# A change to a kernel

A Trainium2 kernel in Tile for eight cores. Each change is traced through the code before it is run; then its result is given, and at the end why.

## The inputs

From the reference program:

~~~python
D_MODEL = 1024
BATCH = 1
SEQ = 1024
DEPTH = 1
MIX_WIDTH = D_MODEL
HGRN_WIDTH = MIX_WIDTH // 2
CONV_WIDTH = MIX_WIDTH - HGRN_WIDTH
HGRN_HEAD_DIM = 128
HGRN_HEADS = HGRN_WIDTH // HGRN_HEAD_DIM
CONV_GROUPS = 4
CONV_GROUP_DIM = CONV_WIDTH // CONV_GROUPS
CONV_TAPS = 3
CHUNK = 64
IN_COLS = 4 * HGRN_WIDTH + 3 * CONV_WIDTH
PEER_HEADS = 8
PEER_NKEYS = 128
PEER_EXPERTS = PEER_NKEYS * PEER_NKEYS
PEER_QDIM = 256
PEER_HALF = PEER_QDIM // 2
PEER_TOPK = 16
TOKEN_BLOCK = 128
EPS = 1e-6
kernel_name = "hymba_hgrn2_shortconv_peer_adaln"
_drawn_inputs = setup_float32
def setup_float32(seed: int = 0) -> dict:
    key = jax.random.key(0)
    ks = jax.random.split(key, 17)
    f32 = jnp.float32
    D = D_MODEL
    return {
        "x": jax.random.normal(ks[0], (BATCH, SEQ, D), f32),
        "c": jax.random.normal(ks[1], (BATCH, D), f32),
        "w_ada": jax.random.normal(ks[2], (DEPTH, D, 6 * D), f32) * (0.5 * D ** -0.5),
        "b_ada": jax.random.normal(ks[3], (DEPTH, 6 * D), f32) * 0.02,
        "norm1_w": 1.0 + 0.02 * jax.random.normal(ks[4], (DEPTH, D), f32),
        "w_in": jax.random.normal(ks[5], (DEPTH, D, IN_COLS), f32) * D ** -0.5,
        "hgrn_lb_logits": jax.random.normal(ks[6], (DEPTH + 1, HGRN_WIDTH), f32) * 0.5,
        "hgrn_onorm_w": 1.0 + 0.02 * jax.random.normal(ks[7], (DEPTH, HGRN_WIDTH), f32),
        "conv_w": jax.random.normal(ks[8], (DEPTH, CONV_TAPS, CONV_WIDTH), f32) * CONV_TAPS ** -0.5,
        "conv_onorm_w": 1.0 + 0.02 * jax.random.normal(ks[9], (DEPTH, CONV_WIDTH), f32),
        "w_out": jax.random.normal(ks[10], (DEPTH, MIX_WIDTH, D), f32) * MIX_WIDTH ** -0.5,
        "norm2_w": 1.0 + 0.02 * jax.random.normal(ks[11], (DEPTH, D), f32),
        "peer_w_query": jax.random.normal(ks[12], (DEPTH, D, PEER_HEADS * PEER_QDIM), f32) * D ** -0.5,
        "peer_sub_keys": jax.random.normal(ks[13], (DEPTH, PEER_HEADS, 2, PEER_NKEYS, PEER_HALF), f32) * PEER_HALF ** -0.5,
        "peer_u": jax.random.normal(ks[14], (DEPTH, PEER_EXPERTS, D), f32) * D ** -0.5,
        "peer_v": jax.random.normal(ks[15], (DEPTH, PEER_EXPERTS, D), f32),
        "final_norm_w": 1.0 + 0.02 * jax.random.normal(ks[16], (D,), f32),
    }
def setup_float32(seed=0):
    import zlib
    import numpy as np
    out = dict(_drawn_inputs(seed))
    spreads = {}
    factors = {'norm1_w': 3.2,
     'hgrn_onorm_w': 51.003,
     'conv_onorm_w': 117.301,
     'final_norm_w': 26.598,
     'norm2_w': 22.288}
    for name, (base, spread) in spreads.items():
        noise = np.random.default_rng([zlib.crc32(name.encode()), seed]).standard_normal(out[name].shape)
        drawn = base * np.exp(spread * noise) if base else spread * noise
        out[name] = __import__('jax').numpy.asarray(drawn.astype(out[name].dtype))
    for name, factor in factors.items():
        out[name] = (out[name] * factor).astype(out[name].dtype)
    return out
def setup_inputs():
    return {k: jnp.asarray(v).astype(jnp.bfloat16) for k, v in setup_float32(0).items()}
~~~

## The kernel

This version passes the check below. Parts that the changes do not touch are left out, as marked.

~~~python
from contextlib import ExitStack
from concourse import mybir, bass
BF = mybir.dt.bfloat16
F32 = mybir.dt.float32
I32 = mybir.dt.int32
U16 = mybir.dt.uint16
ALU = mybir.AluOpType
ACT = mybir.ActivationFunctionType
AX = mybir.AxisListType
RG = [list(range(8))]
EPS = 1e-6
def input_shard_spec():
# ... lines 13 to 24 left out
def after(tc, later, earlier, sync=False):
    cls = mybir.DependencyClass.Sync if sync else mybir.DependencyClass.NoSync
    tc.add_manual_dep(later.ins, earlier.ins.name, mybir.DependencyInfo(cls, mybir.DependencyReason.DATA), reason="order")
def exchange(tc, out, in_, pattern, rearrange=False):
    with tc.collective(replica_groups=RG, shared_outs=[out], sems=1) as cc:
        (sem,) = cc.sems
        kw = {"rearrange": pattern} if rearrange else {"repeat": pattern}
        inc = cc.remote_dma_broadcast_einops(out, in_, remote_sem=sem, **kw)
        cc.wait_inc(sem, inc, acquire=[out])
AG = "R p f -> S p R f"
A2A = "R p S f -> S p R f"
def kernel(tc, ins, outs):
    nc = tc.nc
    V, S, G, T = nc.vector, nc.scalar, nc.gpsimd, nc.tensor
    pid = nc.partition_id()
    head = pid // 2
    half = pid % 2
    slot = pid * half
    def act(out, in_, f, **kw):
        return S.activation(out, in_, f, **kw)
    P = tc.sbuf_pool(name="persist", bufs=1)
    PS = tc.psum_pool(name="ps", bufs=1)
    with P as per, PS as psp, ExitStack() as regions:
        EN = mybir.EngineType
        regions.enter_context(tc.manual_schedule(engines={EN.PE, EN.DVE, EN.Activation, EN.Pool}))
        def bank(dt=F32, shape=(128, 512), tag="A", bufs=5):
            return psp.tile(list(shape), dt, name="bk" + tag, tag=tag, bufs=bufs)
        def tbank(shape, dt):
            return psp.tile(list(shape), dt, name="tb", tag="T", bufs=3)
        identf = per.tile([128, 128], F32, name="identf")
        ident = per.tile([128, 128], BF, name="ident")
        ones = per.tile([128, 128], BF, name="ones")
        onesf = per.tile([128, 128], F32, name="onesf")
# ... lines 58 to 63 left out
        G.affine_select(out=identf[:], in_=onesf[:], pattern=[[-1, 128]], compare_op=ALU.is_equal,
                        fill=0.0, base=0, channel_multiplier=1)
        G.affine_select(out=ident[:], in_=ones[:], pattern=[[-1, 128]], compare_op=ALU.is_equal,
                        fill=0.0, base=0, channel_multiplier=1)
# ... lines 68 to 73 left out
        def rsqrt(out, in_, col):
            act(out, in_, ACT.Ln, bias=epst[:, col:col + 1])
            act(out, out, ACT.Exp, scale=-0.5)
        UT = [per.tile([128, 8, 128], BF, name=f"UT{e}", tag=f"uv{e}") for e in range(16)]
        wq = per.tile([128, 8, 256], BF, name="wq")
        keysT = per.tile([128, 2, 128], BF, name="keysT")
        vT1 = per.tile([128, 20], F32, name="vT1")
        vT = per.tile([128, 21], F32, name="vT")
        modA = per.tile([128, 8, 2], F32, name="modA")
        modB = per.tile([128, 8, 4], F32, name="modB")
        a2 = per.tile([128, 8], F32, name="a2")
        g2bc = per.tile([128, 1024], F32, name="g2bc")
        fwg = per.tile([128, 256], F32, name="fwg")
# ... lines 87 to 96 stand in the diff
            xo = fr.tile([128, 1024], BF, name="xo")
            keys = fr.tile([128, 2, 128], BF, name="keys")
            wout = fr.tile([128, 8, 1024], BF, name="wout")
            r128 = lambda ap: ap.rearrange("o (r c) -> (o r) c", c=128)
            wa = ins["w_ada"][0].rearrange("(k p) n -> p k n", p=128)
            S.dma_start(out=vec1[0:8, :], in_=r128(ins["c"][:, :]))
# ... lines 103 to 109 left out
            vecB = fr.tile([4, 128], BF, name="vecB")
# ... lines 111 to 114 left out
            def paced(out, in_, depth):
                d = nc.sync.dma_start(out=out, in_=in_)
                if len(queue) >= depth:
                    after(tc, d, queue[-depth], sync=True)
                queue.append(d)
                return d
            def late_loads(gate):
                for b in (1, 2, 0, 5, 6, 4, 3):
                    src = ins["w_in"][0, :, bass.ds(head * 128 + 512 * b, 128)]
                    d = nc.sync.dma_start(out=win[:, :, b, :], in_=src.rearrange("(k p) c -> p k c", p=128))
                    after(tc, d, gate, sync=True)
                    queue.append(d)
                    if b == 0:
                        for lo_, n_, v_ in small:
                            nc.sync.dma_start(out=vecs[lo_:lo_ + n_, :], in_=v_)
# ... lines 130 to 151 stand in the diff
            cact = fr.tile([128, 8], BF, name="cact")
            ce = fr.tile([128, 8], F32, name="ce")
            act(ce[:], vT1[:, 0:8], ACT.Exp, scale=-1.0)
# ... lines 155 to 161 stand in the diff
                        T.matmul(mp[:, n:n + 1], lhsT=w[:, k, n * 128:(n + 1) * 128], rhs=cact[:, k:k + 1],
# ... lines 163 to 174 stand in the diff
            def sumsq(t):
                if t % 2 == 0:
                    act(junk[:], xh[:, t, :], ACT.Square, accum_out=ss[:, t:t + 1])
                else:
                    V.scalar_tensor_tensor(junk2[:], xh[:, t, :], 1.0, xh[:, t, :], op0=ALU.mult, op1=ALU.mult, accum_out=ss[:, t:t + 1])
            def scales(t):
                rsqrt(rs[:, t:t + 1], ss[:, t:t + 1], 0)
                V.tensor_scalar(dg[:, t, :], identf[:], rs[:, t:t + 1], 32.0, op0=ALU.mult, op1=ALU.mult)
# ... lines 183 to 189 stand in the diff
            sumsq(1)
            scales(0)
            sumsq(2)
            scales(1)
            sumsq(3)
            scales(2)
            scales(3)
            a1 = fr.tile([128, 8], F32, name="a1")
# ... lines 198 to 276 stand in the diff
                    T.matmul(pv[:, t * 128:(t + 1) * 128], lhsT=hT[:, k, t * 128:(t + 1) * 128], rhs=win[:, k, 2, :],
# ... lines 278 to 304 stand in the diff
                for t in range(4):
                    T.transpose(tk[:, t, :], src[:, t * 128:(t + 1) * 128], ident[:])
                V.tensor_copy(dst[:], tk[:])
                return dst
            tv = tbank([128, 21], BF)
            T.transpose(tv[:], vecs[:], ident[0:21, 0:21])
            V.tensor_copy(vT[:], tv[:])
            won = fr.tile([128, 2], F32, name="won")
            r128f = float(128.0 ** 0.5)
# ... lines 314 to 442 stand in the diff
            def mix(yr, kb, first):
                for d in range(8):
                    for h in range(4):
# ... lines 446 to 454 stand in the diff
                if d % 2:
                    act(sq2[:, d - 1:d + 1, :], x1T[:, d - 1:d + 1, :], ACT.Square)
            pss = psp.tile([128, 128], F32, name="pss", tag="A", bufs=5)
            for d in range(8):
                T.matmul(pss[:], lhsT=ones[:], rhs=sq2[:, d, :], start=(d == 0), stop=(d == 7))
                if d < 5:
                    V.tensor_scalar(x1a[:, d, :], x1T[:, d, :], a2[:, d:d + 1], None, op0=ALU.mult)
                else:
                    act(x1a[:, d, :], x1T[:, d, :], ACT.Copy, scale=a2[:, d:d + 1])
            r2 = fr.tile([128, 128], F32, name="r2")
            rsqrt(r2[:], pss[:], 0)
            z2 = zx[:, 1].rearrange("p d (s t) -> p s d t", s=2)
# ... lines 467 to 473 stand in the diff
                T.transpose(tpk[:, j, :], keys[:, j, :], ident[:])
# ... lines 475 to 485 stand in the diff
                    T.matmul(pw[:, k2 * 128:(k2 + 1) * 128], lhsT=selc[:, c].rearrange("p a b -> p (a b)"), rhs=dgw[:, 2 * c + k2, :],
                             start=(c == 0), stop=(c == 3))
            S.copy(fwg[:], pw[:])
            for q in range(2):
                pb2 = bank()
                for j in range(4):
                    T.matmul(pb2[:, j * 128:(j + 1) * 128], lhsT=onesf[:], rhs=dgg[:, 4 * q + j, :], start=True, stop=True)
                S.copy(g2bc[:, q * 512:(q + 1) * 512], pb2[:])
            x1r = fr.tile([128, 1024], F32, name="x1r", tag="kt")
            scr = nc.dram_tensor("x1scr", [128, 1024], F32)
            for q in range(2):
                px1 = bank()
                for j in range(4):
# ... lines 499 to 528 stand in the diff
                    V.tensor_mul(w, w, Gr[s][:, :, :, 16 * q:16 * q + 16])
            with tc.sbuf_pool(name="route", bufs=1, reuse_waits="tile") as rt:
                qT = rt.tile([128, 2, 8, 2, 64], BF, name="qT", tag="ohj", bufs=2)
                sp = rt.tile([128, 16, 128], F32, name="sp")
                for s in range(2):
                    for z in range(2):
                        pq_ = bank()
                        for k in range(8):
                            T.matmul(pq_[:], lhsT=wq[:, k, z * 128:(z + 1) * 128], rhs=hrhs(s, k), start=(k == 0), stop=(k == 7))
                        S.copy(qT[:, z, :, s, :], pq_[:].rearrange("p (r t) -> p r t", r=8))
                for q in range(4):
                    psr = bank()
                    for j in range(4):
                        r, z = 2 * q + j // 2, j % 2
# ... lines 543 to 549 stand in the diff
                    V.match_replace(sp[:, hp, :], tv16[:, hp, 0:8], sp[:, hp, :], -3.0e38)
                    V.max(tv16[:, hp, 8:16], sp[:, hp, :])
                ki = rt.tile([128, 16, 16], I32, name="ki")
# ... lines 553 to 603 left out
                pT = rt.tile([128, 3, 128, 2], BF, name="pT")
                tp3 = tbank([128, 3, 128], BF)
                for j in range(3):
# ... lines 607 to 612 stand in the diff
                for s in range(2):
                    for b in range(4):
                        tb = slice(s * 64 + b * 16, s * 64 + b * 16 + 16)
                        idx = [pT[:, n, tb, :].unsqueeze(2).to_broadcast([128, 16, 64, 2]) for n in range(3)]
                        ohi = rt.tile([128, 16, 128], BF, name="ohi", tag="ohi", bufs=2)
# ... lines 618 to 621 left out
                        for q in range(4):
# ... lines 623 to 626 left out
                            dst = Gs[s][:, :, :, t0:t0 + 4].rearrange("p c i t -> p t (c i)")
# ... lines 628 to 641 left out
            with tc.sbuf_pool(name="outp", bufs=1, reuse_waits="tile") as ot:
# ... lines 643 to 672 left out
                for q in range(8):
# ... lines 674 to 690 left out
                    with tc.collective(replica_groups=RG, shared_outs=[part], sems=1) as cc:
                        (sem,) = cc.sems
                        inc = cc.remote_dma_broadcast_einops(part, snd[:], remote_sem=sem,
                                                             rearrange="R (S t) (c f) -> S (t c) R f", sizes=dict(c=4))
                        cc.wait_inc(sem, inc, acquire=[part])
                gather_sum(3, high)
                norm_out()
~~~

## The check

Each version is built for the chip and then run in the instruction-level simulator with its race detector on. The run must end, and the outputs must be finite and agree with the reference within bounds. A version can fail by a data race, a semaphore race, a deadlock, NaN or inf, wrong values, a read of memory that it has not written, or a refusal by the build. The simulator fills memory that was never written with NaN and refuses most reads of bytes that still belong to an earlier tile. Tile gives a tile its slot at its first write; tiles of one tag take their slots in the order in which the code first writes them, while other ready work may be reordered; a deadlock over slots is found when the kernel is built.

## Change 1, to the kernel above

~~~diff
--- before.py
+++ after.py
@@ -87,10 +87,12 @@
         blk = per.tile([128, 128], F32, name="blk")
         x1T = per.tile([128, 8, 128], F32, name="x1T")
         h2T = per.tile([128, 2, 8, 64], BF, name="h2T")
+        hAt = per.tile([128, 2, 8, 512], BF, name="hAt")
+        hA = [hAt[:, s] for s in range(2)]
         with tc.sbuf_pool(name="front", bufs=1) as fr:
             vec1 = fr.tile([20, 128], BF, name="vec1")
             vecs = fr.tile([21, 128], BF, name="vecs")
-            wadaA = fr.tile([128, 8, 256], BF, name="wadaA")
+            wadaA = fr.tile([128, 8, 256], BF, name="wadaA", tag="wA")
             wadaB = fr.tile([128, 8, 512], BF, name="wadaB", tag="wb")
             xh = fr.tile([128, 4, 1024], BF, name="xh", tag="xh")
             win = fr.tile([128, 8, 7, 128], BF, name="win")
@@ -130,22 +132,38 @@
                         nc.sync.dma_start(out=vecB[:], in_=r128(ins["b_ada"][:, bass.ds(2048 + pid * 512, 512)]))
                 for q in range(4):
                     paced(wadaB[:, 2 * q:2 * q + 2, :], wa[:, 2 * q:2 * q + 2, bass.ds(2048 + pid * 512, 512)], 4)
-                wo = ins["w_out"][0].rearrange("(k p) d -> p k d", p=128)
-                for q in range(8):
-                    paced(wout[:, q, :], wo[:, q, :], 4)
-            def last_loads(gate):
-                for s in range(2):
-                    d = paced(xo[64 * s:64 * s + 64, :], ins["x"][0, bass.ds(pid * 64 + 512 * s, 64), :], 3)
-                    after(tc, d, gate, sync=True)
-                ustage = []
-                for e in range(16):
-                    u = fr.tile([128, 1024], BF, name="ust", tag="ust", bufs=5)
+            ustage = []
+            def load_table(n):
+                for e in range(len(ustage), n):
+                    u = fr.tile([128, 1024], BF, name="ust", tag="ust", bufs=6)
                     paced(u[:], ins["peer_u"][0, e * 128:(e + 1) * 128, :], 3)
                     ustage.append(u)
-                    if e == 7:
-                        paced(wq[:], ins["peer_w_query"][0].rearrange("(k p) n -> p k n", p=128), 3)
-                        paced(keys[:], ins["peer_sub_keys"][0, 0].rearrange("z n k -> n z k"), 3)
-                return ustage
+            def gated_load(gate, out, in_):
+                after(tc, paced(out, in_, 3), gate, sync=True)
+            wo = ins["w_out"][0].rearrange("(k p) d -> p k d", p=128)
+            scanm = fr.tile([128, 8, 64], F32, name="scanm")
+            V.memset(scanm[:], 1.0)
+            V.memset(scanm[:, :, 0:1], 0.0)
+            sg9 = fr.tile([128, 9, 128], BF, name="sg9")
+            ug = fr.tile([128, 9, 4], BF, name="ug")
+            V.memset(sg9[:, 0, :], 0.0)
+            V.memset(ug[:, 0, :], 0.0)
+            bcum = fr.tile([128, 9], F32, name="bcum")
+            V.memset(bcum[:, 0:1], 0.0)
+            cmask = fr.tile([128, 64], F32, name="cmask")
+            for z in range(2):
+                G.affine_select(out=cmask[64 * z:64 * z + 64, :], in_=onesf[64 * z:64 * z + 64, 0:64], pattern=[[1, 64]],
+                                compare_op=ALU.is_ge, fill=0.0, base=0, channel_multiplier=-1)
+            kt = fr.tile([128, 4, 8, 64], BF, name="kt", tag="kt")
+            G.memset(kt[:], 0.0)
+            sc = fr.tile([128, 4, 128], BF, name="sc")
+            G.memset(sc[:], 0.0)
+            selc = fr.tile([128, 4, 32, 4], F32, name="selc")
+            G.memset(selc[:], 0.0)
+            for c in range(4):
+                G.memset(selc[:, c, :, c:c + 1], 32.0)
+            G.affine_select(out=blk[:], in_=onesf[:], pattern=[[-4, 32], [0, 4]], compare_op=ALU.is_ge, fill=0.0, base=0, channel_multiplier=1)
+            G.affine_select(out=blk[:], in_=blk[:], pattern=[[4, 32], [0, 4]], compare_op=ALU.is_ge, fill=0.0, base=3, channel_multiplier=-1)
             tv1 = tbank([128, 20], BF)
             T.transpose(tv1[:], vec1[:], ident[0:20, 0:20])
             V.tensor_copy(vT1[:], tv1[:])
@@ -155,7 +173,7 @@
             V.tensor_scalar(ce[:], ce[:], 1.0, None, op0=ALU.add)
             V.reciprocal(ce[:], ce[:])
             V.tensor_mul(cact[:], ce[:], vT1[:, 0:8])
-            def modulation(w, cols, bias, out):
+            def modulation(w, cols, bias):
                 mp = bank(shape=(128, cols), tag="T", bufs=3)
                 for n in range(cols):
                     for k in range(8):
@@ -163,12 +181,18 @@
                                  start=(k == 0), stop=(k == 7))
                 mine = fr.tile([128, cols], F32, name=f"mine{cols}")
                 gate = V.tensor_add(mine[:], mp[:], bias)
-                exchange(tc, out, mine[:], AG)
-                return gate
+                return mine, gate
+            lbd = fr.tile([128, 2], F32, name="lbd")
+            V.tensor_sub(lbd[:, 0:1], vT1[:, 19:20], vT1[:, 18:19])
+            V.tensor_sub(lbd[:, 1:2], vT1[:, 18:19], vT1[:, 19:20])
+            act(lbd[:, 0:2], lbd[:, 0:2], ACT.Exp)
+            V.tensor_scalar(lbd[:, 0:2], lbd[:, 0:2], 1.0, None, op0=ALU.add)
+            V.reciprocal(lbd[:, 0:2], lbd[:, 0:2])
+            lb, oml = lbd[:, 0:1], lbd[:, 1:2]
             ss = fr.tile([128, 4], F32, name="ss")
             rs = fr.tile([128, 4], F32, name="rs")
-            junk = fr.tile([128, 1024], BF, name="junk")
-            junk2 = fr.tile([128, 1024], BF, name="junk2")
+            junk = fr.tile([128, 1024], BF, name="junk", tag="j1")
+            junk2 = fr.tile([128, 1024], BF, name="junk2", tag="j2")
             hi = fr.tile([128, 4, 128], BF, name="hi")
             lo = fr.tile([128, 4, 128], BF, name="lo")
             dg = fr.tile([128, 4, 128], F32, name="dg")
@@ -183,7 +207,8 @@
                 V.tensor_copy(hi[:, t, :], dg[:, t, :])
                 V.tensor_sub(lo[:, t, :], dg[:, t, :], hi[:, t, :])
             sumsq(0)
-            gate = modulation(wadaA, 2, vT1[:, 8:10], modA[:])
+            mineA, gate = modulation(wadaA, 2, vT1[:, 8:10])
+            exchange(tc, modA[:], mineA[:], AG)
             late_loads(gate)
             modfA = modA[:].rearrange("p r n -> p (r n)")
             modfB = modB[:].rearrange("p r n -> p (r n)")
@@ -198,79 +223,81 @@
             V.scalar_tensor_tensor(a1[:], modfA[:, 8:16], 1.0, vT1[:, 10:18], op0=ALU.add, op1=ALU.mult)
             hT = fr.tile([128, 8, 512], BF, name="hT")
             pts = [bank() if d < 5 else bank(tag="T", bufs=3) for d in range(8)]
-            for t in range(4):
+            H = (slice(0, 256), slice(256, 512))
+            for hh in range(2):
+                for t in (2 * hh, 2 * hh + 1):
+                    for d in range(8):
+                        o = pts[d][:, t * 128:(t + 1) * 128]
+                        w = xh[:, t, d * 128:(d + 1) * 128]
+                        T.matmul(o, lhsT=w, rhs=hi[:, t, :], start=True, stop=False)
+                        T.matmul(o, lhsT=w, rhs=lo[:, t, :], start=False, stop=True)
                 for d in range(8):
-                    o = pts[d][:, t * 128:(t + 1) * 128]
-                    w = xh[:, t, d * 128:(d + 1) * 128]
-                    T.matmul(o, lhsT=w, rhs=hi[:, t, :], start=True, stop=False)
-                    T.matmul(o, lhsT=w, rhs=lo[:, t, :], start=False, stop=True)
-            for d in range(8):
-                if d % 2:
-                    V.tensor_scalar(hT[:, d, :], pts[d][:], a1[:, d:d + 1], modfA[:, d:d + 1], op0=ALU.mult, op1=ALU.add)
-                else:
-                    act(hT[:, d, :], pts[d][:], ACT.Identity, scale=a1[:, d:d + 1], bias=modfA[:, d:d + 1])
-            regions.close()
-            regions.enter_context(tc.manual_schedule(engines={EN.PE, EN.Pool}))
-            lbd = fr.tile([128, 2], F32, name="lbd")
-            V.tensor_sub(lbd[:, 0:1], vT1[:, 19:20], vT1[:, 18:19])
-            V.tensor_sub(lbd[:, 1:2], vT1[:, 18:19], vT1[:, 19:20])
-            act(lbd[:, 0:2], lbd[:, 0:2], ACT.Exp)
-            V.tensor_scalar(lbd[:, 0:2], lbd[:, 0:2], 1.0, None, op0=ALU.add)
-            V.reciprocal(lbd[:, 0:2], lbd[:, 0:2])
-            lb, oml = lbd[:, 0:1], lbd[:, 1:2]
-            scanm = fr.tile([128, 8, 64], F32, name="scanm")
-            V.memset(scanm[:], 1.0)
-            V.memset(scanm[:, :, 0:1], 0.0)
-            cmask = fr.tile([128, 64], F32, name="cmask")
-            for z in range(2):
-                G.affine_select(out=cmask[64 * z:64 * z + 64, :], in_=onesf[64 * z:64 * z + 64, 0:64], pattern=[[1, 64]],
-                                compare_op=ALU.is_ge, fill=0.0, base=0, channel_multiplier=-1)
-            def project(b):
-                p = bank()
-                for k in range(8):
-                    T.matmul(p[:], lhsT=win[:, k, b, :], rhs=hT[:, k, :], start=(k == 0), stop=(k == 7))
+                    h = H[hh]
+                    if d % 2:
+                        V.tensor_scalar(hT[:, d, h], pts[d][:, h], a1[:, d:d + 1], modfA[:, d:d + 1], op0=ALU.mult, op1=ALU.add)
+                    else:
+                        act(hT[:, d, h], pts[d][:, h], ACT.Identity, scale=a1[:, d:d + 1], bias=modfA[:, d:d + 1])
+            def project(b, cols=slice(0, 512), out=None, ks=range(8)):
+                p = out or bank()
+                for k in ks:
+                    T.matmul(p[:, cols], lhsT=win[:, k, b, :], rhs=hT[:, k, cols], start=(k == 0), stop=(k == 7))
                 return p
-            f512 = lambda name, dt=F32: fr.tile([128, 512], dt, name=name, tag="x", bufs=13) if dt == F32 else fr.tile([128, 512], dt, name=name)
-            pf = project(1)
-            fc, ee, l1, l2, sg, kk, bb = [f512(n) for n in ("fc", "ee", "l1", "l2", "sg", "kk", "bb")]
-            V.tensor_scalar(fc[:], pf[:], -10.0, None, op0=ALU.max)
-            act(ee[:], fc[:], ACT.Exp, scale=-1.0)
-            act(l1[:], ee[:], ACT.Ln, scale=lb, bias=onesf[:, 0:1])
-            act(l2[:], ee[:], ACT.Ln, bias=onesf[:, 0:1])
-            V.tensor_sub(l1[:], l1[:], l2[:])
-            V.tensor_tensor_scan(bb[:], scanm[:].rearrange("p a b -> p (a b)"), l1[:], 0.0, op0=ALU.mult, op1=ALU.add)
-            act(sg[:], l2[:], ACT.Exp, scale=-1.0)
-            V.scalar_tensor_tensor(kk[:], ee[:], oml, sg[:], op0=ALU.mult, op1=ALU.mult)
+            def f512(name, dt=F32):
+                return fr.tile([128, 512], dt, name=name, tag="x" if dt == F32 else name, bufs=13 if dt == F32 else 1)
+            yr0 = fr.tile([128, 8, 64], BF, name="yr0")
+            yr1 = fr.tile([128, 8, 64], BF, name="yr1")
+            state_in, tail_in = sg9[:, 1:9, :], ug[:, 1:9, :]
+            links = ExitStack()
+            cc = links.enter_context(tc.collective(replica_groups=RG, shared_outs=[state_in, tail_in, modB[:], yr0[:], yr1[:], hA[0], hA[1]], sems=7))
+            def post(n, out, in_, **kw):
+                return n, out, cc.remote_dma_broadcast_einops(out, in_, remote_sem=cc.sems[n], **kw)
+            def take(n, out, inc):
+                cc.wait_inc(cc.sems[n], inc, acquire=[out])
+            pf = bank()
+            for hh in range(2):
+                project(1, H[hh], pf)
+            fc, ee, l1, l2, sg, kk, bb, kd = [f512(n) for n in ("fc", "ee", "l1", "l2", "sg", "kk", "bb", "kd")]
+            kdb = f512("kdb", BF)
+            keb = f512("keb", BF)
             b3 = bb[:].rearrange("p (c s) -> p c s", c=8)
             b4 = bb[:].rearrange("p (c i s) -> p c i s", c=8, i=4)
             bmid = b4[:, :, :, 7:8]
             blast = b3[:, :, 63:64]
             blf = blast.rearrange("p c o -> p (c o)")
+            kd3 = kd[:].rearrange("p (c s) -> p c s", c=8)
+            scanf = scanm[:].rearrange("p a b -> p (a b)")
+            def floor_f(h):
+                V.tensor_scalar(fc[:, h], pf[:, h], -10.0, None, op0=ALU.max)
+            def logs(h):
+                act(ee[:, h], fc[:, h], ACT.Exp, scale=-1.0)
+                act(l1[:, h], ee[:, h], ACT.Ln, scale=lb, bias=onesf[:, 0:1])
+                act(l2[:, h], ee[:, h], ACT.Ln, bias=onesf[:, 0:1])
+            def decay(hh):
+                h, c = H[hh], slice(4 * hh, 4 * hh + 4)
+                V.tensor_sub(l1[:, h], l1[:, h], l2[:, h])
+                V.tensor_tensor_scan(bb[:, h], scanf[:, h], l1[:, h], 0.0, op0=ALU.mult, op1=ALU.add)
+                V.tensor_tensor(kd3[:, c], blast[:, c].to_broadcast([128, 4, 64]), b3[:, c], op=ALU.subtract)
+            def exps(h):
+                act(sg[:, h], l2[:, h], ACT.Exp, scale=-1.0)
+                act(kd[:, h], kd[:, h], ACT.Exp)
+            def keys_(h):
+                V.scalar_tensor_tensor(kk[:, h], ee[:, h], oml, sg[:, h], op0=ALU.mult, op1=ALU.mult)
+                V.tensor_mul(kdb[:, h], kd[:, h], kk[:, h])
+            floor_f(H[0])
+            logs(H[0])
+            floor_f(H[1])
+            decay(0)
+            logs(H[1])
+            exps(H[0])
+            decay(1)
+            V.tensor_tensor_scan(bcum[:, 1:9], onesf[:, 0:8], blf, 0.0, op0=ALU.mult, op1=ALU.add)
+            bx = f512("bx")
+            G.tensor_tensor(bx[:].rearrange("p (c s) -> p c s", c=8), b3, bcum[:, 0:8].unsqueeze(2).to_broadcast([128, 8, 64]), op=ALU.add)
+            exps(H[1])
+            keys_(H[0])
+            keys_(H[1])
             dec = fr.tile([128, 8], F32, name="dec")
             act(dec[:], blf, ACT.Exp)
-            def qside():
-                e1 = f512("e1")
-                G.tensor_tensor(e1[:].rearrange("p (c i s) -> p c i s", c=8, i=4), b4, bmid.to_broadcast([128, 8, 4, 16]), op=ALU.subtract)
-                act(e1[:], e1[:], ACT.Exp)
-                qt = f512("qt", BF)
-                V.tensor_mul(qt[:], e1[:], qs[:])
-                eb = f512("eb")
-                act(eb[:], bb[:], ACT.Exp)
-                qd = f512("qd", BF)
-                V.tensor_mul(qd[:], eb[:], qs[:])
-                act(bx[:], bx[:], ACT.Exp)
-                qx = f512("qx", BF)
-                V.tensor_mul(qx[:], bx[:], qs[:])
-                kt = fr.tile([128, 4, 8, 64], BF, name="kt", tag="kt")
-                G.memset(kt[:], 0.0)
-                k3 = kk[:].rearrange("p (c s) -> p c s", c=8)
-                for i in range(4):
-                    n = 16 * (i + 1)
-                    kdf = f512("kdf")[:].rearrange("p (c s) -> p c s", c=8)
-                    G.tensor_tensor(kdf[:, :, 0:n], bmid[:, :, i, :].to_broadcast([128, 8, n]), b3[:, :, 0:n], op=ALU.subtract)
-                    act(kdf[:, :, 0:n], kdf[:, :, 0:n], ACT.Exp)
-                    V.tensor_mul(kt[:, i, :, 0:n], kdf[:, :, 0:n], k3[:, :, 0:n])
-                return qt, qd, qx, kt
             pv = bank()
             for t in range(4):
                 for k in range(8):
@@ -278,27 +305,22 @@
                              start=(k == 0), stop=(k == 7))
             vt = fr.tile([128, 4, 128], BF, name="vt")
             S.copy(vt[:].rearrange("p a b -> p (a b)"), pv[:])
-            kd = f512("kd")
-            kd3 = kd[:].rearrange("p (c s) -> p c s", c=8)
-            V.tensor_tensor(kd3, blast.to_broadcast([128, 8, 64]), b3, op=ALU.subtract)
-            act(kd[:], kd[:], ACT.Exp)
-            kdb = f512("kdb", BF)
-            V.tensor_mul(kdb[:], kd[:], kk[:])
-            bcum = fr.tile([128, 9], F32, name="bcum")
-            V.memset(bcum[:, 0:1], 0.0)
-            V.tensor_tensor_scan(bcum[:, 1:9], onesf[:, 0:8], blf, 0.0, op0=ALU.mult, op1=ALU.add)
-            bx = f512("bx")
-            G.tensor_tensor(bx[:].rearrange("p (c s) -> p c s", c=8), b3, bcum[:, 0:8].unsqueeze(2).to_broadcast([128, 8, 64]), op=ALU.add)
             ke = f512("ke")
             act(ke[:], bx[:], ACT.Exp, scale=-1.0, bias=bcum[:, 8:9])
-            keb = f512("keb", BF)
             V.tensor_mul(keb[:], ke[:], kk[:])
-            pqq = project(0)
-            qs = f512("qs")
-            S.copy(qs[:], pqq[:])
+            e1 = f512("e1")
+            G.tensor_tensor(e1[:].rearrange("p (c i s) -> p c i s", c=8, i=4), b4, bmid.to_broadcast([128, 8, 4, 16]), op=ALU.subtract)
             pc = project(5)
             csb = f512("csb")
             S.copy(csb[:], pc[:])
+            eb = f512("eb")
+            act(eb[:], bb[:], ACT.Exp)
+            kdf = []
+            for i in range(4):
+                n = 16 * (i + 1)
+                kdf.append(f512("kdf")[:].rearrange("p (c s) -> p c s", c=8)[:, :, 0:n])
+                G.tensor_tensor(kdf[i], bmid[:, :, i, :].to_broadcast([128, 8, n]), b3[:, :, 0:n], op=ALU.subtract)
+            act(e1[:], e1[:], ACT.Exp)
             def flip(src, name):
                 dst = fr.tile([128, 4, 128], BF, name=name)
                 tk = tbank([128, 4, 128], BF)
@@ -314,129 +336,151 @@
             V.tensor_scalar(won[:, 0:1], vT[:, 8:9], r128f, None, op0=ALU.mult)
             V.tensor_scalar(won[:, 1:2], vT[:, 12:13], r128f, None, op0=ALU.mult)
             kdT = flip(kdb, "kdT")
+            keT = flip(keb, "keT")
             kvp = [bank() for _ in range(2)]
             for c in range(8):
                 z, t = c % 2, c // 2
                 T.matmul(kvp[z][:, t * 128:(t + 1) * 128], lhsT=kdT[64 * z:64 * z + 64, t, :], rhs=vt[64 * z:64 * z + 64, t, :],
                          start=True, stop=True)
+            pse = bank(shape=(128, 128), tag="T", bufs=3)
+            for t in range(4):
+                T.matmul(pse[:], lhsT=keT[:, t, :], rhs=vt[:, t, :], start=(t == 0), stop=(t == 3))
+            send = fr.tile([128, 128], BF, name="send")
+            sent = S.copy(send[:], pse[:])
+            load_table(4)
+            for q in range(8):
+                gated_load(sent, wout[:, q, :], wo[:, q, :])
+            for s in range(2):
+                paced(xo[64 * s:64 * s + 64, :], ins["x"][0, bass.ds(pid * 64 + 512 * s, 64), :], 3)
+            got = post(0, state_in, send[:], repeat=AG)
+            take(*got)
+            pqq = project(0)
+            qs = f512("qs")
+            st = fr.tile([128, 8, 128], F32, name="st", tag="wA")
+            stb = fr.tile([128, 7, 128], BF, name="stb")
+            k3 = kk[:].rearrange("p (c s) -> p c s", c=8)
+            V.tensor_copy(st[:, 0, :], kvp[0][:, 0:128])
+            for c in range(1, 7):
+                z, t = c % 2, c // 2
+                if c < 5:
+                    n = 16 * c
+                    act(kdf[c - 1], kdf[c - 1], ACT.Exp)
+                    V.tensor_mul(kt[:, c - 1, :, 0:n], kdf[c - 1], k3[:, :, 0:n])
+                V.scalar_tensor_tensor(st[:, c, :], st[:, c - 1, :], dec[:, c:c + 1], kvp[z][:, t * 128:(t + 1) * 128],
+                                       op0=ALU.mult, op1=ALU.add)
+            S.copy(qs[:], pqq[:])
+            qt = f512("qt", BF)
+            V.tensor_mul(qt[:], e1[:], qs[:])
+            qd = f512("qd", BF)
+            G.tensor_tensor(qd[:], eb[:], qs[:], op=ALU.mult)
+            sin = fr.tile([128, 128], BF, name="sin")
+            S.copy(sin[:], sg9[:, bass.ds(slot, 1), :].rearrange("p a b -> p (a b)"))
+            act(bx[:], bx[:], ACT.Exp)
+            S.copy(stb[:], st[:, 0:7, :])
             px = project(6)
             up = fr.tile([128, 514], F32, name="up")
             V.tensor_mul(up[:, 2:514], px[:], csb[:])
-            keT = flip(keb, "keT")
-            pse = bank(shape=(128, 128), tag="T", bufs=3)
-            for t in range(4):
-                T.matmul(pse[:], lhsT=keT[:, t, :], rhs=vt[:, t, :], start=(t == 0), stop=(t == 3))
-            send = fr.tile([128, 132], BF, name="send")
-            sent = S.copy(send[:, 0:128], pse[:])
-            V.tensor_copy(send[:, 128:130], up[:, 512:514])
-            V.tensor_sub(send[:, 130:132], up[:, 512:514], send[:, 128:130])
-            sg9 = fr.tile([128, 9, 132], BF, name="sg9")
-            G.memset(sg9[:, 0, :], 0.0)
-            qt, qd, qx, kt = qside()
-            exchange(tc, sg9[:, 1:9, :], send[:], AG)
-            ustage = last_loads(sent)
-            st = fr.tile([128, 7, 128], F32, name="st")
-            stb = fr.tile([128, 7, 128], BF, name="stb")
-            V.tensor_copy(st[:, 0, :], kvp[0][:, 0:128])
-            for c in range(1, 7):
-                z, t = c % 2, c // 2
-                V.scalar_tensor_tensor(st[:, c, :], st[:, c - 1, :], dec[:, c:c + 1], kvp[z][:, t * 128:(t + 1) * 128],
-                                       op0=ALU.mult, op1=ALU.add)
-            S.copy(stb[:], st[:])
-            sin = fr.tile([128, 132], BF, name="sin")
-            S.copy(sin[:], sg9[:, bass.ds(slot, 1), :].rearrange("p a b -> p (a b)"))
-            def flips():
-                for e in range(16):
-                    for q in range(2):
-                        tp = tbank([128, 4, 128], BF)
-                        for j in range(4):
-                            T.transpose(tp[:, j, :], ustage[e][:, (4 * q + j) * 128:(4 * q + j + 1) * 128], ident[:])
-                        dst = UT[e][:, 4 * q:4 * q + 4, :]
-                        if q:
-                            V.tensor_copy(dst, tp[:])
-                        else:
-                            S.copy(dst, tp[:])
-                        yield
-            table = flips()
-            def flip_table(n):
-                for _ in range(n):
-                    next(table, None)
-            pb = project(4)
-            bsb = f512("bsb")
-            S.copy(bsb[:], pb[:])
-            pg = project(3)
-            tvB = tbank([128, 4], BF)
-            T.transpose(tvB[:], vecB[:], ident[0:4, 0:4])
-            vTB = fr.tile([128, 4], F32, name="vTB")
-            V.tensor_copy(vTB[:], tvB[:])
-            modulation(wadaB, 4, vTB[:], modB[:])
-            dgs = fr.tile([128, 2, 8, 128], F32, name="dgs", tag="wb")
-            dgg, dgw = dgs[:, 0], dgs[:, 1]
-            identb = identf[:].unsqueeze(1).to_broadcast([128, 8, 128])
-            selc = fr.tile([128, 4, 32, 4], F32, name="selc")
-            V.tensor_add(up[:, 0:2], sin[:, 128:130], sin[:, 130:132])
-            yc = f512("yc")
-            act(yc[:], up[:, 0:512], ACT.Copy, scale=vT[:, 9:10])
-            V.scalar_tensor_tensor(yc[:], up[:, 1:513], vT[:, 10:11], yc[:], op0=ALU.mult, op1=ALU.add)
-            V.scalar_tensor_tensor(yc[:], up[:, 2:514], vT[:, 11:12], yc[:], op0=ALU.mult, op1=ALU.add)
-            V.tensor_mul(yc[:], yc[:], bsb[:])
-            sq = f512("sq", BF)
-            act(sq[:], yc[:], ACT.Square)
+            utail = fr.tile([128, 4], BF, name="utail")
+            V.tensor_copy(utail[:, 0:2], up[:, 512:514])
+            V.tensor_sub(utail[:, 2:4], up[:, 512:514], utail[:, 0:2])
+            got = post(1, tail_in, utail[:], repeat=AG)
             psc = bank()
             for c in range(8):
                 z, t = c % 2, c // 2
                 for i in range(4):
                     T.matmul(psc[64 * z:64 * z + 64, t * 128 + 64 * z + 16 * i:t * 128 + 64 * z + 16 * i + 16], lhsT=kt[:, i, c, :],
                              rhs=qt[:, c * 64 + 16 * i:c * 64 + 16 * i + 16], start=True, stop=True)
-            sc = fr.tile([128, 4, 128], BF, name="sc")
-            G.memset(sc[:], 0.0)
             ps4 = psc[:].rearrange("p (t u) -> p t u", t=4)
             for z in range(2):
                 sl = slice(64 * z, 64 * z + 64)
                 V.tensor_tensor(sc[sl, :, sl], ps4[sl, :, sl], cmask[sl, :].unsqueeze(1).to_broadcast([64, 4, 64]), op=ALU.mult)
+            pg = project(3)
+            qx = f512("qx", BF)
+            G.tensor_tensor(qx[:], bx[:], qs[:], op=ALU.mult)
+            take(*got)
+            yc = f512("yc")
+            def taps(lo_, hi_):
+                act(yc[:, lo_:hi_], up[:, lo_:hi_], ACT.Copy, scale=vT[:, 9:10])
+                for j in (1, 2):
+                    V.scalar_tensor_tensor(yc[:, lo_:hi_], up[:, lo_ + j:hi_ + j], vT[:, 9 + j:10 + j], yc[:, lo_:hi_], op0=ALU.mult, op1=ALU.add)
+            taps(2, 512)
+            po = bank()
+            for t in range(4):
+                T.matmul(po[:, t * 128:(t + 1) * 128], lhsT=vt[:, t, :], rhs=sc[:, t, :], start=(t == 0), stop=False)
+            for c in range(1, 8):
+                T.matmul(po[:, c * 64:(c + 1) * 64], lhsT=stb[:, c - 1, :], rhs=qd[:, c * 64:(c + 1) * 64], start=False, stop=False)
+            T.matmul(po[:], lhsT=sin[:], rhs=qx[:], start=False, stop=True)
+            gs = f512("gs")
+            ge = f512("ge")
+            V.tensor_scalar(ge[:], pg[:], -40.0, None, op0=ALU.max)
+            V.tensor_add(up[:, 0:2], ug[:, bass.ds(slot, 1), 0:2].rearrange("p a b -> p (a b)"), ug[:, bass.ds(slot, 1), 2:4].rearrange("p a b -> p (a b)"))
+            taps(0, 2)
+            act(ge[:], ge[:], ACT.Exp, scale=-1.0)
+            act(ge[:], ge[:], ACT.Ln, bias=onesf[:, 0:1])
+            sqo = f512("sqo", BF)
+            act(sqo[:], po[:], ACT.Square)
+            act(ge[:], ge[:], ACT.Exp, scale=-1.0)
+            V.scalar_tensor_tensor(gs[:], pg[:], won[:, 0:1], ge[:], op0=ALU.mult, op1=ALU.mult)
+            os_ = f512("os")
+            V.tensor_mul(os_[:], po[:], gs[:])
+            pb = project(4, ks=range(0, 4))
+            pn = bank()
+            T.matmul(pn[:], lhsT=ones[:], rhs=sqo[:], start=True, stop=True)
+            project(4, out=pb, ks=range(4, 8))
+            ro = f512("ro")
+            rsqrt(ro[:], pn[:], 1)
+            yT0 = fr.tile([128, 8, 64], BF, name="yT0")
+            sent0 = V.tensor_mul(yT0[:].rearrange("p a b -> p (a b)"), os_[:], ro[:])
+            got0 = post(3, yr0[:], yT0[:], rearrange=A2A)
+            gated_load(sent0, wq[:], ins["peer_w_query"][0].rearrange("(k p) n -> p k n", p=128))
+            paced(keys[:], ins["peer_sub_keys"][0, 0].rearrange("z n k -> n z k"), 3)
+            load_table(8)
+            V.tensor_mul(yc[:], yc[:], pb[:])
+            sq = f512("sq", BF)
+            act(sq[:], yc[:], ACT.Square)
+            tvB = tbank([128, 4], BF)
+            T.transpose(tvB[:], vecB[:], ident[0:4, 0:4])
+            vTB = fr.tile([128, 4], F32, name="vTB")
+            V.tensor_copy(vTB[:], tvB[:])
+            mineB, _ = modulation(wadaB, 4, vTB[:])
+            gotB = post(2, modB[:], mineB[:], repeat=AG)
             pq = bank()
             T.matmul(pq[:], lhsT=ones[:], rhs=sq[:], start=True, stop=True)
             rc = f512("rc")
             rsqrt(rc[:], pq[:], 1)
             yT1 = fr.tile([128, 8, 64], BF, name="yT1")
             V.scalar_tensor_tensor(yT1[:].rearrange("p a b -> p (a b)"), yc[:], won[:, 1:2], rc[:], op0=ALU.mult, op1=ALU.mult)
-            yr1 = fr.tile([128, 8, 64], BF, name="yr1")
-            exchange(tc, yr1[:], yT1[:], A2A, rearrange=True)
-            flip_table(6)
-            po = bank()
-            for t in range(4):
-                T.matmul(po[:, t * 128:(t + 1) * 128], lhsT=vt[:, t, :], rhs=sc[:, t, :], start=(t == 0), stop=False)
-            for c in range(1, 8):
-                T.matmul(po[:, c * 64:(c + 1) * 64], lhsT=stb[:, c - 1, :], rhs=qd[:, c * 64:(c + 1) * 64], start=False, stop=False)
-            T.matmul(po[:], lhsT=sin[:, 0:128], rhs=qx[:], start=False, stop=True)
-            gs = f512("gs")
-            ge = f512("ge")
-            V.tensor_scalar(ge[:], pg[:], -40.0, None, op0=ALU.max)
-            act(ge[:], ge[:], ACT.Exp, scale=-1.0)
-            act(ge[:], ge[:], ACT.Ln, bias=onesf[:, 0:1])
-            act(ge[:], ge[:], ACT.Exp, scale=-1.0)
-            V.scalar_tensor_tensor(gs[:], pg[:], won[:, 0:1], ge[:], op0=ALU.mult, op1=ALU.mult)
-            sqo = f512("sqo", BF)
-            act(sqo[:], po[:], ACT.Square)
-            pn = bank()
-            T.matmul(pn[:], lhsT=ones[:], rhs=sqo[:], start=True, stop=True)
-            os_ = f512("os")
-            V.tensor_mul(os_[:], po[:], gs[:])
-            ro = f512("ro")
-            rsqrt(ro[:], pn[:], 1)
-            yT0 = fr.tile([128, 8, 64], BF, name="yT0")
-            V.tensor_mul(yT0[:].rearrange("p a b -> p (a b)"), os_[:], ro[:])
-            yr0 = fr.tile([128, 8, 64], BF, name="yr0")
-            exchange(tc, yr0[:], yT0[:], A2A, rearrange=True)
+            take(*got0)
+            take(*gotB)
+            take(*post(4, yr1[:], yT1[:], rearrange=A2A))
+            def flips(source, dve):
+                for e, u in source:
+                    for q in range(2):
+                        tp = tbank([128, 4, 128], BF)
+                        for j in range(4):
+                            T.transpose(tp[:, j, :], u[:, (4 * q + j) * 128:(4 * q + j + 1) * 128], ident[:])
+                        dst = UT[e][:, 4 * q:4 * q + 4, :]
+                        if q and dve:
+                            V.tensor_copy(dst, tp[:])
+                        else:
+                            S.copy(dst, tp[:])
+                        yield
+            table = flips(list(enumerate(ustage)), True)
+            def flip_table(n):
+                for _ in range(n):
+                    next(table, None)
+            dgs = fr.tile([128, 2, 8, 128], F32, name="dgs", tag="wb")
+            dgg, dgw = dgs[:, 0], dgs[:, 1]
+            identb = identf[:].unsqueeze(1).to_broadcast([128, 8, 128])
             V.scalar_tensor_tensor(a2[:], modfB[:, 16:24], 1.0, vT[:, 0:8], op0=ALU.add, op1=ALU.mult)
             V.tensor_scalar(a2[:], a2[:], 32.0, None, op0=ALU.mult)
-            xoT = fr.tile([128, 8, 128], BF, name="xoT")
+            xoT = fr.tile([128, 8, 128], BF, name="xoT", tag="j2")
             for q in range(2):
                 tp = tbank([128, 4, 128], BF)
                 for j in range(4):
                     T.transpose(tp[:, j, :], xo[:, (4 * q + j) * 128:(4 * q + j + 1) * 128], ident[:])
                 S.copy(xoT[:, 4 * q:4 * q + 4, :], tp[:])
-            sq2 = fr.tile([128, 8, 128], BF, name="sq2")
+            sq2 = fr.tile([128, 8, 128], BF, name="sq2", tag="j1")
             zx = fr.tile([128, 2, 8, 128], F32, name="zx", tag="xh")
             x1a = zx[:, 0]
             pm = [bank() for _ in range(2)]
@@ -446,9 +490,9 @@
                         T.matmul(pm[d // 4][:, d % 4 * 128:d % 4 * 128 + 128], lhsT=wout[:, kb + h, d * 128:(d + 1) * 128],
                                  rhs=yr[:, 2 * h:2 * h + 2, :], start=(first and d % 4 == 0 and h == 0),
                                  stop=(not first and d % 4 == 3 and h == 3))
-            mix(yr1, 4, True)
-            flip_table(5)
-            mix(yr0, 0, False)
+            mix(yr0, 0, True)
+            flip_table(4)
+            mix(yr1, 4, False)
             for d in range(8):
                 V.scalar_tensor_tensor(x1T[:, d, :], pm[d // 4][:, d % 4 * 128:d % 4 * 128 + 128], modfB[:, d:d + 1], xoT[:, d, :],
                                        op0=ALU.mult, op1=ALU.add)
@@ -467,7 +511,8 @@
             for s in range(2):
                 tok = slice(64 * s, 64 * s + 64)
                 V.tensor_tensor(z2[:, s], x1a[:, :, tok], r2[:, tok].unsqueeze(1).to_broadcast([128, 8, 64]), op=ALU.mult)
-                V.tensor_tensor(h2T[:, s], z2[:, s], modfB[:, 8:16].unsqueeze(2).to_broadcast([128, 8, 64]), op=ALU.add)
+                last = V.tensor_tensor(h2T[:, s], z2[:, s], modfB[:, 8:16].unsqueeze(2).to_broadcast([128, 8, 64]), op=ALU.add)
+            got = [post(5 + s, hA[s], h2T[:, s].rearrange("p k t -> p (k t)"), repeat=AG) for s in range(2)]
             flip_table(32)
             tpk = tbank([128, 2, 128], BF)
             for j in range(2):
@@ -475,11 +520,6 @@
             S.copy(keysT[:], tpk[:])
             G.tensor_tensor(dgg, identb, modfB[:, 24:32].unsqueeze(2).to_broadcast([128, 8, 128]), op=ALU.mult)
             G.tensor_tensor(dgw, identb, vT[:, 13:21].unsqueeze(2).to_broadcast([128, 8, 128]), op=ALU.mult)
-            G.memset(selc[:], 0.0)
-            for c in range(4):
-                G.memset(selc[:, c, :, c:c + 1], 32.0)
-            G.affine_select(out=blk[:], in_=onesf[:], pattern=[[-4, 32], [0, 4]], compare_op=ALU.is_ge, fill=0.0, base=0, channel_multiplier=1)
-            G.affine_select(out=blk[:], in_=blk[:], pattern=[[4, 32], [0, 4]], compare_op=ALU.is_ge, fill=0.0, base=3, channel_multiplier=-1)
             pw = bank(shape=(128, 256))
             for k2 in range(2):
                 for c in range(4):
@@ -499,30 +539,37 @@
                     T.transpose(px1[:, j * 128:(j + 1) * 128], x1T[:, 4 * q + j, :], identf[:])
                 S.copy(x1r[:, q * 512:(q + 1) * 512], px1[:])
             nc.sync.dma_start(out=scr[:, :], in_=x1r[:])
+            for g_ in got:
+                take(*g_)
+            links.close()
         regions.close()
         regions.enter_context(tc.manual_schedule(engines={EN.PE}))
         with tc.sbuf_pool(name="late", bufs=1, reuse_waits="tile") as lt:
-            hAt = lt.tile([128, 2, 8, 512], BF, name="hAt")
-            hA = [hAt[:, s] for s in range(2)]
-            for s in range(2):
-                exchange(tc, hA[s], h2T[:, s].rearrange("p k t -> p (k t)"), AG)
             hrhs = lambda s, k: hA[s].rearrange("p r (k t) -> p r k t", k=8)[:, :, k, :]
             W = lt.tile([128, 16, 8, 8, 16], BF, name="W")
             Wv = lambda i, s: W[:, i, 4 * s:4 * s + 4].rearrange("p q r t -> p r q t")
-            Gr = [lt.tile([128, 8, 16, 64], BF, name=f"Gr{s}") for s in range(2)]
+            Gr0 = lt.tile([128, 8, 16, 64], BF, name="Gr0")
+            ust2 = lt.tile([128, 8, 1024], BF, name="ust2", tag="gr1")
+            for e in range(8):
+                d = paced(ust2[:, e, :], ins["peer_u"][0, (8 + e) * 128:(9 + e) * 128, :], 4)
+                after(tc, d, last, sync=True)
+            table2 = flips([(8 + e, ust2[:, e]) for e in range(8)], False)
             def gemm1():
                 for s in range(2):
                     for i in range(16):
+                        if s == 0 and 6 <= i < 14:
+                            next(table2)
+                            next(table2)
                         pa = bank()
                         for k in range(8):
                             T.matmul(pa[:], lhsT=UT[i][:, k, :], rhs=hrhs(s, k), start=(k == 0), stop=(k == 7))
                         yield act(Wv(i, s), pa[:].rearrange("p (r q t) -> p r q t", r=8, q=4), ACT.Gelu)
             units = gemm1()
+            done = []
             def run(n):
-                m = None
                 for _ in range(n):
-                    m = next(units, None) or m
-                return m
+                    done.extend(x for x in [next(units, None)] if x is not None)
+                return done[-1]
             def gated(s):
                 for q in range(4):
                     w = W[:, :, 4 * s + q].rearrange("p i r t -> p r i t")
@@ -543,7 +590,7 @@
                         T.matmul(psr[:, j * 128:(j + 1) * 128], lhsT=qT[:, z, r].rearrange("p s t -> p (s t)"), rhs=keysT[:, z, :], start=True, stop=True)
                     V.scalar_tensor_tensor(sp[:, 4 * q:4 * q + 4, :].bitcast(I32), psr[:].bitcast(I32).rearrange("p (a b) -> p a b", a=4),
                                            -128, iotai[:], op0=ALU.bitwise_and, op1=ALU.bitwise_or)
-                run(8)
+                run(11)
                 tv16 = rt.tile([128, 16, 16], F32, name="tv16")
                 for hp in range(16):
                     V.max(tv16[:, hp, 0:8], sp[:, hp, :])
@@ -607,6 +654,7 @@
                     T.transpose(tp3[:, j, :], pair[:, j, :], ident[:])
                 V.tensor_copy(pT[:], tp3[:].unsqueeze(3).to_broadcast([128, 3, 128, 2]))
                 run(5)
+                Gr = [Gr0, lt.tile([128, 8, 16, 64], BF, name="Gr1", tag="gr1")]
                 Gs = [rt.tile([128, 8, 16, 64], BF, name=f"Gs{s}", tag="g", bufs=2) for s in range(2)]
                 two = lambda ap: ap.rearrange("p t (a z) -> p t a z", z=2)
                 io = [t[:].rearrange("p (a z) -> p a z", z=2).unsqueeze(1).to_broadcast([128, 16, 64, 2]) for t in (iota1, iota0)]
~~~

### Trace

1. The hunks, in order.
- `hAt` moves to the `per` pool (16384 B); `wadaA` gets tag `wA`.
- Loads: `ust` goes to 6 buffers and 8 tiles; `wout` and `wq` get new gates, `xo` and `keys` new places in the queue. Constants (`scanm`, `sg9`, `ug`, `bcum`, `cmask`, `kt`, `sc`, `selc`, `blk`) are set earlier.
- `modulation` no longer exchanges; `lbd` moves up; `junk`/`junk2` get tags `j1`/`j2`.
- `pts`, `hT` and `pf` work in halves; one collective with seven semaphores opens; the first `regions.close()` goes.
- State and tail are sent apart; the conv path, `po`, `pb` and both `yr` exchanges are reordered; `st`, `xoT`, `sq2` take shared tags.
- `h2T` is posted in the front; `ust2` and `Gr1` share tag `gr1`; flips for UT[8..15] move into `gemm1`.

2. Space. Per-partition bytes, rounded to 32. Printed `per` tiles: constants 1536, UT 32768, wq 4096, keysT 512, vT1, vT, modA, modB and a2 416, g2bc 4096, fwg 1024, blk 512, x1T 4096, h2T 2048, hAt 16384: 67488. Front: vec1 through vecB 54528, ust 12288, early constants 11936, small tiles 224, j1+j2 4096, hi/lo/dg 4096, a1 and hT 8224, x 26624, yr 2048, seven BF tiles 7168, dec to keT 3136, send to utail 4416, yT 2048, vTB and r2 544: 141376. The sum is 208864, against about 212992 usable according to the Trainium skill's SBUF page. Lines 58 to 73 hold the unprinted `epst` and iota tiles. The uses of `iotai` (4×128 I32) and the two BF iotas suggest about 2.6 KiB, giving about 211.5 thousand. It fits on that reading, narrowly; the unseen lines keep it from being certain. In the late phase, `per` grows by what `lt` loses.

3. Do the shared tags match and release? `wA`: 8·256·2 = 4096 and `st` 8·128·4 = 4096; `wadaA`'s last reader is modulation A, well before `V.tensor_copy(st[:, 0, :], ...)`. `j1`, `j2`: 2048 each; the `sumsq` calls precede `xoT` and `sq2`. `gr1`: 8·1024·2 = 16384 = 8·16·64·2. Closed.

4. Tag `x`, 13 slots. First writes: fc, ee, l1, l2, bb, kd, sg, bx, kk, ke, e1, csb, eb make 13; `kdf` needs four more. By then fc, l1, l2, ee, sg, kd have their last readers in `logs`, `decay` and `keys_`, and ke's is the `keb` product. Seven free slots cover four `kdf`, `qs` and `yc`. Later ones come from kk, e1, csb, eb. Every release precedes its successor in program order, so no cycle.

5. Tag `A`, five banks: pf, pv, pc, kvp0, kvp1; pqq, px, psc, pg, po, pb, pn, pq, then pm0 and pm1 each take a bank that an earlier tile has left. Every needed reader is earlier in the code. The three `T` slots turn over likewise.

6. Does the half split break accumulation? `pts[d]` columns 0:256 are evacuated before PE goes on to t=2 in the same bank. Tile orders same-bank accesses of two engines, so there is no collision. `start=True` at t=2 clears bits, not data, over the bank (the Trainium skill's PSUM page), and t=0,1 are finished groups. `pf` is alike: H[0] ends at k=7 before H[1] starts. For `pb`, k=0..3, then `pn` in another bank, then k=4..7 with start false: pb's bits remain set. It adds correctly.

7. Half arithmetic. `decay(0)` scans columns 0:256 and subtracts for chunks 0..3; `scanm` is zero at each chunk start, so initial 0.0 for columns 256:512 is right. `kdf`: c=1 gives n=16, i=0; c=4 gives n=64, i=3; the rest of `kt` is zero from the Pool memset. `st` gets indices 0..6, which `stb` copies, and `po` reads 0..6 for c=1..7.

8. Are the received bytes written before they are read? `slot` is pid for odd cores, else 0; slice 0 of `sg9` and `ug` is memset, slices 1..8 arrive by AG. `sin` follows `take(*got)` on semaphore 0; the read of `ug` follows the second take. Tail: `up[512:514]` as high plus residue, summed into `up[0:2]`. `taps(2,512)` reads up 2..513, all written; `taps(0,2)` reads 0..3 after the add.

9. Semaphores. Indices 0 state, 1 tail, 2 modB, 3 yr0, 4 yr1, 5 and 6 hA: seven, each posted and taken once. Could cores deadlock? The order is post0, take0, post1, take1, post3, post2, take3, take2, post4, take4, post5, post6, take5, take6, the same on every core, with every post before its take and no post needing a later take. All outputs are listed in `shared_outs`, and none has a use before the opening. `exchange(modA)` is complete before it, and `links.close()` follows the last take.

10. Does extending manual order to DVE and Activation create a cycle? ACT's `S.copy(sin...)` waits for state, whose `send` copy came earlier on ACT. Pool's `qd` waits for `qs` and `eb`, both computed by earlier code. No backward need appears.

11. `ust`: eight tiles in six slots. The loads for e=6 and e=7 wait for flips of e=0 and 1, which `flip_table(4)` performs after `mix(yr0...)`. That mix needs `wout` and yr0, not tiles 6 or 7; `wq` and `keys` are queued ahead of them. `flip_table(32)` finishes the remaining 12 steps. No cycle.

12. Late flips: i=6 writes UT[8], i=13 writes UT[15], two `next` each, 16 in all, equal to 8·2 yields. UT[8] is first read at i=8. Is `Gr1` made only after the flips are traced? `run(11)` plus `run(5)` makes 16 units at least, past i=13. `gated` reads the name `Gr` when called, printed use being later.

13. New operands: Pool products use SBUF only; `V.tensor_mul(yc, yc, pb)` and `V.tensor_mul(up..., px, csb)` each take one PSUM input. Moved `mix` flags: yr0 starts at h=0, d%4=0; yr1 stops. Sound.

14. Nothing traced leads to a failure. The riskiest new access is the split-slot read of `ug`/`sg9` through one long collective, closed by `take` with `acquire=[out]`; the remaining exposure is the thin space margin. The forecast is a pass.

Verdict before the run: it passes the check (chance of passing: 77 in 100).

### Result

The version passed the check.

## Why change 1 passed

A near version was refused by the build:

~~~text
ValueError: Not enough space for pool "front" with 149.5625 kb per partition, max_allocated=0 in MemoryType.SB. There was 139.40625 kb per partition left
Pool allocated at kernel.py:114
~~~

From that version to this one (the hunks that bear on the fault; one other is left out):

~~~diff
--- before.py
+++ after.py
@@ -93,5 +93,5 @@
             vec1 = fr.tile([20, 128], BF, name="vec1")
             vecs = fr.tile([21, 128], BF, name="vecs")
-            wadaA = fr.tile([128, 8, 256], BF, name="wadaA")
+            wadaA = fr.tile([128, 8, 256], BF, name="wadaA", tag="wA")
             wadaB = fr.tile([128, 8, 512], BF, name="wadaB", tag="wb")
             xh = fr.tile([128, 4, 1024], BF, name="xh", tag="xh")
@@ -136,5 +136,5 @@
             def load_table(n):
                 for e in range(len(ustage), n):
-                    u = fr.tile([128, 1024], BF, name="ust", tag="ust", bufs=8)
+                    u = fr.tile([128, 1024], BF, name="ust", tag="ust", bufs=6)
                     paced(u[:], ins["peer_u"][0, e * 128:(e + 1) * 128, :], 3)
                     ustage.append(u)
@@ -192,6 +192,6 @@
             ss = fr.tile([128, 4], F32, name="ss")
             rs = fr.tile([128, 4], F32, name="rs")
-            junk = fr.tile([128, 1024], BF, name="junk")
-            junk2 = fr.tile([128, 1024], BF, name="junk2")
+            junk = fr.tile([128, 1024], BF, name="junk", tag="j1")
+            junk2 = fr.tile([128, 1024], BF, name="junk2", tag="j2")
             hi = fr.tile([128, 4, 128], BF, name="hi")
             lo = fr.tile([128, 4, 128], BF, name="lo")
@@ -357,5 +357,5 @@
             pqq = project(0)
             qs = f512("qs")
-            st = fr.tile([128, 7, 128], F32, name="st")
+            st = fr.tile([128, 8, 128], F32, name="st", tag="wA")
             stb = fr.tile([128, 7, 128], BF, name="stb")
             k3 = kk[:].rearrange("p (c s) -> p c s", c=8)
@@ -475,5 +475,5 @@
             V.scalar_tensor_tensor(a2[:], modfB[:, 16:24], 1.0, vT[:, 0:8], op0=ALU.add, op1=ALU.mult)
             V.tensor_scalar(a2[:], a2[:], 32.0, None, op0=ALU.mult)
-            xoT = fr.tile([128, 8, 128], BF, name="xoT")
+            xoT = fr.tile([128, 8, 128], BF, name="xoT", tag="j2")
             for q in range(2):
                 tp = tbank([128, 4, 128], BF)
@@ -481,5 +481,5 @@
                     T.transpose(tp[:, j, :], xo[:, (4 * q + j) * 128:(4 * q + j + 1) * 128], ident[:])
                 S.copy(xoT[:, 4 * q:4 * q + 4, :], tp[:])
-            sq2 = fr.tile([128, 8, 128], BF, name="sq2")
+            sq2 = fr.tile([128, 8, 128], BF, name="sq2", tag="j1")
             zx = fr.tile([128, 2, 8, 128], F32, name="zx", tag="xh")
             x1a = zx[:, 0]
~~~

The change could most easily have broken on space. `hAt` puts 16384 bytes into the persistent pool, and the front pool's `ust` staging goes from five buffers to six.

The message fixes the rule: front must fit what is left. The near version asked for 149.5625 KiB (153152 bytes) and 139.40625 KiB (142752) remained, a shortage of 10400 bytes.

The differing lines give back 11776 bytes:
- `bufs=8` to `bufs=6` on `ust`: 4096.
- `st` with `tag="wA"`, reusing `wadaA`'s 4096-byte slot: 3584.
- `xoT` with `tag="j2"`, reusing `junk2`: 2048.
- `sq2` with `tag="j1"`, reusing `junk`: 2048.

Front becomes 141376 bytes, leaving 1376. The smallest saving is 2048, so by this count omitting any one of them would be refused again (not run).

Sharing is sound because the earlier owners are finished. `wadaA` is last read in `modulation(wadaA, 2, ...)`, and `junk` and `junk2` are last written in the `sumsq` calls. Both come ahead of the new tiles' first writes, and Tile waits for the slot's release.

With six `ust` slots, tiles 6 and 7 need tiles 0 and 1 released. `flip_table(4)` does that after `mix(yr0, 0, True)`, which needs neither late tile.

The refusal is a build result, so the near version gave no program.

On a chip. No chip run of this version is shown, and a pass in the simulator leaves that open.

The trace in hindsight. The forecast was right. Step 2 decided it: its front total of 141376 bytes equals the refused 153152 less the 11776 saved. Steps 3 and 11 close the reuse of the slots.

One detail proves false. Step 4 puts the last reader of `l2` in `logs`, `decay` and `keys_`, but `act(sg[:, h], l2[:, h], ACT.Exp, scale=-1.0)` in `exps` reads it last. `exps(H[1])` still comes before the first `kdf` write, so step 4's count of free slots stands. The printed persistent tiles recount to 67488. If the limit is exactly 212992, which the SBUF page gives only as about 208 KiB, the message's 142752 left puts the unprinted ones at 2752 bytes. Step 2's "about 2.6 KiB" was a guess at left-out lines 58 to 73, and it landed near. The result settles its open doubt, "narrowly": the margin is 1376 bytes.

Step 12 also leans on an order of use of `Gr` that is only partly printed.

To carry over. When a change moves a large tile into a longer-lived pool, add both pools in bytes, counting each tag once at its largest tile times its bufs. Then check that every tile newly sharing a slot is first written after the earlier owner's last use or, as with `ust`, that this last use needs neither the new tile nor anything queued behind its write.
